# A change to a kernel

A Trainium2 kernel in raw Bass. Each change is traced through the code before it is run; then its result is given, and at the end why.

## The inputs

From the reference program:

~~~python
D_MODEL = 1024
BATCH = 1
SEQ = 256
DEPTH = 1
CHUNK = 64
EPS = 1e-6
ATTN_HEAD_DIM = 64
ATTN_WIDTH = D_MODEL // 2
ATTN_HEADS = ATTN_WIDTH // ATTN_HEAD_DIM
LEFT_CHUNKS = 8
BAND = (LEFT_CHUNKS + 1) * CHUNK
REL_CLIP = 128
N_REL = 2 * REL_CLIP + 1
DN_HEAD_DIM = 128
DN_WIDTH = D_MODEL - ATTN_WIDTH
DN_HEADS = DN_WIDTH // DN_HEAD_DIM
CONV_WIDTH = 4
MIX_WIDTH = ATTN_WIDTH + DN_WIDTH
IN_PROJ_WIDTH = 3 * ATTN_WIDTH + 4 * DN_WIDTH + 2 * DN_HEADS
PEER_HEADS = 8
PEER_KEY_DIM = 256
PEER_HALF = PEER_KEY_DIM // 2
N_KEYS = 128
N_EXPERTS = N_KEYS * N_KEYS
PEER_TOPK = 16
PEER_BLOCK = 128
HG_HEADS = 8
HG_DK = 128
HG_DV = 128
HG_KEY_WIDTH = HG_HEADS * HG_DK
HG_WIDTH = HG_HEADS * HG_DV
SB_HEADS = 16
SB_DH = 64
SB_WIDTH = SB_HEADS * SB_DH
SB_BLOCK = 128
FF_HIDDEN = (8 * D_MODEL + 3 * 256 - 1) // (3 * 256) * 256
IN_SPLITS = (HG_KEY_WIDTH, HG_KEY_WIDTH, HG_WIDTH, HG_WIDTH, SB_WIDTH, SB_WIDTH, SB_WIDTH, D_MODEL, D_MODEL)
IN_WIDTH = sum(IN_SPLITS)
def setup_inputs(seed=0):
    out = dict(first_inputs(seed))
    for name, value in second_inputs(seed + 1).items():
        if name != "x":
            out[name + "_2"] = value
    return out
def setup_inputs(seed=0):
    import zlib
    import numpy as np
    out = dict(_drawn_inputs(seed))
    spreads = {}
    factors = {'norm1_gain': 5.356,
     'attn_q_gain': 8.0,
     'attn_k_gain': 8.0,
     'attn_out_gain': 23.629,
     'dn_a_log': 3.118,
     'dn_out_gain': 7.685,
     'norm2_gain': 10.959,
     'peer_query_gain': 13.057,
     'norm1_gain_2': 3.928,
     'hg_out_norm_2': 107.8,
     'sb_q_norm_2': 40.235,
     'sb_k_norm_2': 36.854,
     'norm2_gain_2': 14.806}
    for name, (base, spread) in spreads.items():
        noise = np.random.default_rng([zlib.crc32(name.encode()), seed]).standard_normal(out[name].shape)
        drawn = base * np.exp(spread * noise) if base else spread * noise
        out[name] = jnp.asarray(drawn.astype(out[name].dtype))
    for name, factor in factors.items():
        out[name] = (out[name] * factor).astype(out[name].dtype)
    return out
~~~

## The kernel

This version passes the check below. Parts that the changes do not touch are left out, as marked.

~~~python
from contextlib import ExitStack
import concourse.bass as bass
from concourse import mybir
F32 = mybir.dt.float32
F32R = mybir.dt.float32r
U32 = mybir.dt.uint32
ALU = mybir.AluOpType
ACT = mybir.ActivationFunctionType
AX = mybir.AxisListType.X
P = 128
D = 1024
KT = D // P
S = 256
TT = S // P
EPS = 1e-6
NEG = -1e30
SLOTS = 4
SLOT = 2048
# ... lines 19 to 21 left out
O_CONST = 0
# ... lines 23 to 27 left out
O_RING = O_W_LO + BUFFERS * UNIT
O_R = O_RING + SLOTS * SLOT
O_PICKS = O_R + P * S
O_ONE = O_PICKS + 3 * S + 640
O_ST = O_ONE + 2048
# ... lines 33 to 37 left out
    def add(self, count, source, cols, turned=False):
# ... lines 39 to 53 left out
        start, _, source, cols, _, _, _ = seg
# ... lines 55 to 80 left out
    def __init__(self, eng, sem, done=0):
        self.eng, self.sem, self.done = eng, sem, done
# ... lines 83 to 86 left out
class Pieces:
# ... lines 88 to 91 left out
    def __getitem__(self, key):
        _, k, tokens = key
        return self.piece(k)[:, k if k < 2 else (k + 2) % 4, tokens]
def build(nc, A, out):
    with ExitStack() as ctx:
        lead = ctx.enter_context(nc.sbuf_tensor("lead", [P, O_R], F32))
        mem = ctx.enter_context(nc.sbuf_tensor("mem", [P, WORDS - O_R], F32))
        mem_base = nc.sbuf_base - 4 * WORDS
        ps = ctx.enter_context(nc.psum_tensor("ps", [P, 8, 512], F32))
# ... lines 101 to 107 stand in the diff
        def lasting_sem(name):
            return ctx.enter_context(nc.semaphore(name))
        def sem(name):
            stage_sems.append(nc.alloc_semaphore(name))
            return stage_sems[-1]
# ... lines 113 to 116 left out
        def at(off, *shape):
            n = 1
            for s in shape:
                n *= s
            v = lead[:, off:off + n] if off < O_R else mem[:, off - O_R:off - O_R + n]
            if len(shape) == 2:
                v = v.rearrange("p (a b) -> p a b", b=shape[1])
            elif len(shape) == 3:
                v = v.rearrange("p (a b c) -> p a b c", b=shape[1], c=shape[2])
            return v
        def wide(ap, n):
            return ap.unsqueeze(2).to_broadcast([ap.shape[0], ap.shape[1], n])
# ... lines 129 to 135 left out
        iota = at(O_CONST + 896, P)
        zeros = at(O_CONST + 1024, P)
        eps = at(O_CONST + 1152, 1)
        tiny = at(O_CONST + 1160, 160)
# ... lines 140 to 156 left out
        landed = [lasting_sem(f"landed{i}") for i in range(SLOTS)]
        hi_ready, lo_ready = lasting_sem("hi_ready"), lasting_sem("lo_ready")
        unit_used, mod_used = lasting_sem("unit_used"), lasting_sem("mod_tile_used")
# ... lines 160 to 200 left out
        def split_hi(act, n, g, u, rounds):
# ... lines 202 to 204 left out
            act.copy(w_hi[g % BUFFERS], st.words(n, u * UNIT, UNIT)).then_inc(hi_ready, 1)
        def split_lo(dve, n, g, u, rounds):
            dve.wait_ge(hi_ready, rounds * (UPC * SLOTS) + (g + 1))
            dve.tensor_tensor(w_lo[g % BUFFERS], st.words(n, u * UNIT, UNIT), w_hi[g % BUFFERS].bitcast(F32),
                              ALU.subtract).then_inc(lo_ready, 1)
# ... lines 210 to 216 left out
        def product_group(pe, c, g, rounds, kind, left, norm=None):
# ... lines 218 to 269 left out
        def transposes(pe, pairs):
            for o, i in pairs:
                last = pe.transpose(o, i, ident[0:i.shape[0], 0:i.shape[0]])
            return last
        def turn_rows(pe, rows, s_t, b0=0):
            for q in range(4):
                transposes(pe, [(psf[:, b0 * 512 + (k * TT + tt) * P:b0 * 512 + (k * TT + tt + 1) * P],
                                 rows[:, tt, k * P:(k + 1) * P])
                                for k in (2 * q, 2 * q + 1) for tt in range(TT)]).then_inc(s_t, 1)
        def turned_hi(act, s_t, s_hi, b0=0, o_hi=O_X_HI):
            for q in range(4):
                act.wait_ge(s_t, b0 + q + 1)
                act.copy(atr(o_hi, KT * S)[:, q * 512:(q + 1) * 512], ps[:, b0 + q, :]).then_inc(s_hi, 1)
        def turned_lo(dve, s_hi, s_lo, b0=0, o_hi=O_X_HI, o_lo=O_X_LO):
            for q in range(4):
                dve.wait_ge(s_hi, b0 + q + 1)
                hi, lo = (atr(o, KT * S)[:, q * 512:(q + 1) * 512] for o in (o_hi, o_lo))
                dve.tensor_tensor(lo, ps[:, b0 + q, :], hi.bitcast(F32), ALU.subtract).then_inc(s_lo, 1)
# ... lines 288 to 305 left out
        O_B = O_A + TT * D
# ... lines 307 to 318 left out
        s_fill = [lasting_sem(f"fill_loaded{i}") for i in range(FILLS)]
        gate_turned = at(O_R + 4 * D, P)[0:KT]
        s_mod = lasting_sem("mod_tile_done")
# ... lines 322 to 354 left out
        def load_gate(eng, row):
            eng.wait_ge(s_grow, 16)
            eng.dma_start(row, gate_rows.to_broadcast([P, D])).then_inc(s_grow, 16)
        def norm_roots(act, rows, src, s_sq, s_src=None):
            for tt in range(TT):
                if s_src is not None:
                    act.wait_ge(s_src, tt + 1)
                act.activation(rows[:, tt, :], src[:, tt, :], ACT.Square, accum_out=tiny[:, tt:tt + 1]).then_inc(s_sq, 1)
# ... lines 363 to 366 left out
        class Norm:
            def __init__(self, tag, rows, src, scale, shift=None, full=None, bank0=4):
                self.bank0 = bank0
                self.rows, self.src, self.scale, self.shift, self.full = rows, src, scale, shift, full
                (self.s_inv, self.s_h, self.s_t, self.s_full, self.s_hi, self.s_lo) = (sem(f"{tag}_{n}") for n in (
                    "inverse", "rows", "transposed", "full", "hi", "lo"))
            def inverse(self, dve):
                dve.reciprocal(tiny[:, 4:6], tiny[:, 2:4]).then_inc(self.s_inv, 1)
                dve.wait_ge(self.s_inv, 1)
                dve.tensor_scalar(self.rows[:, 0, :], self.src[:, 0, :], tiny[:, 4:5], None, ALU.mult).then_inc(self.s_h, 1)
            def other_row(self, act):
                act.wait_ge(self.s_inv, 1)
                act.activation(self.rows[:, 1, :], self.src[:, 1, :], ACT.Identity, scale=tiny[:, 5:6]).then_inc(self.s_h, 1)
# ... lines 380 to 384 left out
            def hi(self, act, q):
                act.wait_ge(self.s_t, q + 1)
# ... lines 387 to 433 left out
        class Turn:
# ... lines 435 to 437 left out
            def inverse(self, dve):
# ... lines 439 to 443 left out
            def pair(self, v, q):
# ... lines 445 to 458 left out
        HA, DA = 8, 64
# ... lines 460 to 463 left out
        O_BT = O_B + 4096 + 6144
# ... lines 465 to 484 left out
        with nc.Block() as block:
# ... lines 486 to 502 left out
            def _(pool):
# ... lines 504 to 507 left out
                for m, op, fill, base, pattern, mult in (
# ... lines 509 to 511 left out
                    step(pool.affine_select(out=m, in_=m, compare_op=op, fill=fill, base=base,
                                            pattern=[[pattern, P]], channel_multiplier=mult))
                pool.iota(iota, pattern=[[1, P]], base=0, channel_multiplier=0,
                          allow_small_or_imprecise_dtypes=True).then_inc(s_const, 1)
# ... lines 516 to 747 left out
        def level_masks(pool, masks, levels, sem_steps, flip):
            step = Steps(pool, sem_steps)
            step(pool.memset(masks, 0.0))
            for i in range(levels):
# ... lines 752 to 755 left out
                step(pool.affine_select(out=v, in_=v, compare_op=ALU.is_ge, fill=0.0, base=-lo,
                                        pattern=[[-2 * s_, P // (2 * s_)], [0, s_]], channel_multiplier=1))
                step(pool.affine_select(out=v, in_=v, compare_op=ALU.is_ge, fill=0.0, base=lo + s_ - 1,
                                        pattern=[[2 * s_, P // (2 * s_)], [0, s_]], channel_multiplier=-1))
# ... lines 760 to 783 left out
        s_tr, s_ev_v, s_ev_a, s_sc, s_diff, s_exp, s_pt, s_ptv, s_o, s_osq, s_ostd, s_dv = (
# ... lines 785 to 788 left out
        s_gpre, s_ge, s_gl, s_g, s_gcm, s_ln, s_root = (sem("dn_" + n) for n in (
            "gate_sum", "gate_exp", "gate_ln", "gate", "cumulated", "norm_ln", "norm_roots"))
        with nc.Block() as block:
            @block.sync
            def _(sp):
                sp.dma_start(dn_par[:, 0:4], A["dn_a_log"].to_broadcast([P, 4])).then_inc(s_par_dn, 16)
                sp.dma_start(dn_par[:, 4:8], A["dn_dt_bias"].to_broadcast([P, 4])).then_inc(s_par_dn, 16)
                sp.dma_start(dn_gain, A["dn_out_gain"].to_broadcast([P, P])).then_inc(s_gain_dn, 16)
# ... lines 797 to 805 left out
            def _(dve):
# ... lines 807 to 817 left out
                for half in range(2):
                    hs = slice(half * 4, half * 4 + 4)
# ... lines 820 to 832 left out
                for b in range(6):
                    dve.wait_ge(s_pt, b + 1)
# ... lines 835 to 842 left out
                dve.tensor_copy(g_wide, wide(g_, P)).then_inc(s_g, 1)
                dve.wait_ge(s_ge, 3)
# ... lines 845 to 848 left out
                dve.tensor_tensor(fit, strict_low.unsqueeze(1).to_broadcast([P, U, P]), wide(beta_, P), ALU.mult).then_inc(s_fit, 1)
# ... lines 850 to 863 left out
            def _(act):
# ... lines 865 to 871 left out
                act.activation(tmp_, tmp_, ACT.Exp, scale=-1.0).then_inc(s_ge, 1)
                act.wait_ge(s_par_dn, 32)
                act.activation(dn_par[:, 8:12], dn_par[:, 0:4], ACT.Exp).then_inc(s_ge, 1)
                act.activation(by_tile(beta_), ab[:, :, 0, :], ACT.Exp, scale=-1.0).then_inc(s_ge, 1)
# ... lines 876 to 888 left out
                act.wait_ge(s_ge, 1)
                act.activation(tmp_, tmp_, ACT.Ln, bias=1.0).then_inc(s_gl, 1)
                for i in range(2):
                    act.wait_ge(s_ssum, i + 1)
                    act.activation(qk_roots[:, i, :], psf[:, 2560:3584], ACT.Ln, bias=eps).then_inc(s_ln, 1)
                for i in range(2):
                    act.wait_ge(s_ln, i + 1)
                    act.activation(qk_roots[:, i, :], qk_roots[:, i, :], ACT.Exp, scale=-0.5).then_inc(s_root, 1)
# ... lines 897 to 900 left out
            def _(pe):
# ... lines 902 to 910 left out
                def products(half):
                    def product(n, second):
                        hd = 4 * half + n
                        rows = slice(hd % 2 * DA, hd % 2 * DA + DA)
# ... lines 915 to 944 left out
                for b in range(6):
# ... lines 946 to 951 left out
                    transposes(pe, [(ps[:, prob_bank[b], j * P:(j + 1) * P],
                                     prob[:, (4 * b + j) // 3, (4 * b + j) % 3 * P:(4 * b + j) % 3 * P + P])
                                    for j in range(4)]).then_inc(s_pt, 1)
# ... lines 955 to 969 left out
                for u in range(U):
                    mm = pe.matmul(psf[:, 2560 + u * P:2560 + (u + 1) * P], g_wide[:, u, :], upper, start=True, stop=True)
# ... lines 972 to 981 left out
        wT = at(O_X_LO, HD, P)
        kdec = at(O_X_LO + 512, HD, P)
        assert O_C + 8 * 1024 <= WORDS
# ... lines 985 to 990 stand in the diff
        with nc.Block() as block:
            @block.sync
            def _(sp):
                for h in range(2):
                    sp.dma_start(gate_bias[h * 64:h * 64 + 1, :].rearrange("o (k p) -> o k p", p=P),
                                 A["b_ada"][:, 2 * KT + 4 * h:2 * KT + 4 * h + 4].rearrange("p (o k) -> o k p", o=1))\
                        .then_inc(s_gbias, 16)
# ... lines 998 to 1003 stand in the diff
                pool.affine_select(out=DT, in_=DT, compare_op=ALU.is_ge, fill=0.0, base=0, pattern=[[0, U], [1, P]],
# ... lines 1005 to 1010 stand in the diff
                act.activation(Dm, Dm, ACT.Exp).then_inc(s_dexp, 1)
                act.activation(DT, DT, ACT.Exp).then_inc(s_dexp, 1)
                act.activation(egk_[:, 0:HD], egk_[:, 0:HD], ACT.Exp).then_inc(s_gexp, 1)
                act.wait_ge(s_tk, 1)
                act.wait_ge(s_beg, 1)
                kt = psf[:, 2048:3072].rearrange("p (u t) -> p u t", t=P)
# ... lines 1017 to 1022 left out
            def _(dve):
                step = Steps(dve, s_dv)
                step(dve.tensor_tensor(Dm, wide(gc_, P), gcB, ALU.subtract))
                dve.tensor_scalar(DT, Dm, -1.0, 0.0, ALU.mult, ALU.min).then_inc(s_diff, 1)
                dve.wait_ge(s_diff, 1)
                dve.tensor_tensor(egk_[:, 0:HD], gcB[:, 0:HD, P - 1], gc_[:, 0:HD], ALU.subtract)
# ... lines 1029 to 1032 left out
                dve.tensor_copy(T, unit_blocks.to_broadcast([P, U, HP]))
                dve.tensor_copy(TI, unit_blocks.to_broadcast([P, U, HP]))
# ... lines 1035 to 1037 left out
                gram = psf[:, 0:1024].rearrange("p (u t) -> p u t", t=P)
                for rows, cols in ends:
                    dve.tensor_tensor(L[rows, :, :], gram[rows, :, cols], Dm[rows, :, cols], ALU.mult)
# ... lines 1041 to 1045 left out
                dve.tensor_tensor(AT, psf[:, 1024:2048].rearrange("p (u t) -> p u t", t=P), DT, ALU.mult).then_inc(s_L, 1)
# ... lines 1047 to 1067 left out
        (s_u, s_ue, s_uT, s_w, s_wT, s_st, s_ste, s_wS, s_vn, s_o, s_oe, s_std, s_dv) = (sem("delta_" + n) for n in (
            "u", "u0_copied", "u1_copied", "w", "w_copied", "state", "state_copied", "w_state", "v_new", "out",
            "out_sums", "out_std", "steps"))
        with nc.Block() as block:
# ... lines 1072 to 1089 left out
            def _(pe):
# ... lines 1091 to 1137 left out
                mm.then_inc(s_st, 1)
# ... lines 1139 to 1160 left out
            def _(act):
                act.activation(conv[:, 8:12, :], conv[:, 8:12, :], ACT.Silu).then_inc(s_silu, 1)
                act.copy(gate_row, ps[:, 7, :]).then_inc(s_silu, 1)
                for i in range(1, 6):
                    for a in range(2):
# ... lines 1166 to 1168 left out
                        act.copy(XC[:, 4 * a:4 * a + 4, :], ps[:, a, 0:256].rearrange("p (u t) -> p u t", t=HP)).then_inc(s_xe, 1)
                    if i == 1:
                        for tt in range(TT):
                            act.activation(at(O_C + 8 * 1024 + 128, 512), mix[:, tt, 0:512], ACT.Square,
                                           accum_out=tiny[:, 128 + tt:129 + tt]).then_inc(s_osq, 1)
                            act.wait_ge(s_osq, tt + 1)
                        act.activation(tiny[:, 130:132], tiny[:, 128:130], ACT.Sqrt, bias=eps, scale=1.0 / 512).then_inc(s_ostd, 1)
# ... lines 1176 to 1182 left out
                act.copy(XL[0:HP, :, :], ps[0:HP, 0, :].rearrange("p (u t) -> p u t", t=HP)).then_inc(s_xe, 1)
                for rows, cols in ends:
                    act.copy(TI_all[rows, :, cols], TI[rows, :, :]).then_inc(s_diag, 1)
                act.wait_ge(s_w, 1)
                act.copy(wT, ps[:, 2, :].rearrange("p (u t) -> p u t", t=P)).then_inc(s_wT, 1)
                act.wait_ge(s_st, 1)
                act.copy(state, ps[:, 3, :].rearrange("p (u t) -> p u t", t=P)).then_inc(s_ste, 1)
# ... lines 1190 to 1203 left out
            def _(dve):
                step = Steps(dve, s_dv)
                for i in range(6):
                    for a in range(2):
# ... lines 1208 to 1214 left out
                        dve.tensor_tensor(v, v, half_columns(ps[:, 4 + a, 0:256], i, 1), ALU.subtract).then_inc(s_T, 1)
# ... lines 1216 to 1237 left out
                dve.tensor_tensor(vnew[:, HD:U, :], vnew[:, HD:U, :], ps[:, 4, :].rearrange("p (u t) -> p u t", t=P),
                                  ALU.subtract).then_inc(s_vn, 1)
# ... lines 1240 to 1309 left out
        def product_rows(tt, j=0):
# ... lines 1311 to 1337 left out
        NH, KD, NK, TOP = 8, 256, 128, 16
        acts = at(O_R, P, S)
        CLEAR = 83
        O_Q = O_R + CLEAR * S
        qT = at(O_Q - 2 * NH * S, 2 * NH, S)
        qrows = at(O_Q, TT, NH * KD)
        score = at(O_Q, TT * 2 * NH, NK)
        O_K = O_Q + TT * NH * KD
# ... lines 1346 to 1348 left out
        O_V = O_K + 768
        best = at(O_V, TT * 2 * NH, TOP)
        best_at = at(O_V + 512, TT * 2 * NH, TOP)
        best_ix = at(O_V + 1024, TT * 2 * NH, TOP)
        picked = at(O_V + 1536, TT * NH, TOP)
        picked_at = at(O_V + 1792, TT * NH, TOP)
        O_M = O_V + 2048
        cand = at(O_M, TT * NH, TOP * TOP)
        part_of = at(O_M + 4096, 2, P)
        part_u = at(O_M + 4352, 2, P)
        assert O_M + 4608 <= O_R + P * S
        pickT = at(O_PICKS, 3, S)
        (s_ld, s_qa, s_qv, s_sq, s_std, s_qn, s_kt, s_kto, s_t, s_tv, s_ta, s_sc, s_scv, s_sca, s_dv) = (
            sem("query_" + n) for n in (
                "params", "rows_act", "rows_dve", "squares", "std", "normed", "keys_transposed", "keysT", "transposed",
                "qT_dve", "qT_act", "scores", "scores_dve", "scores_act", "steps"))
        norm2 = Norm("norm2", h, x, norm_scale, norm_shift, at(O_P1, KT, S))
        with nc.Block() as block:
# ... lines 1367 to 1370 left out
            def _(sp):
                sp.dma_start(x_spill, at(O_R, TT * D)).then_inc(s_sp, 16)
                sp.dma_start(keys[:, 0, :], A["peer_sub_keys_1"][0]).then_inc(s_ld, 16)
                sp.dma_start(keys[:, 1, :], A["peer_sub_keys_2"][0]).then_inc(s_ld, 16)
# ... lines 1375 to 1380 stand in the diff
                for c in range(4):
                    if c >= 2:
                        pe.wait_ge(s_qv, c - 1)
                        pe.wait_ge(s_qa, c - 1)
# ... lines 1385 to 1389 left out
                for b in range(8):
# ... lines 1391 to 1397 left out
                    transposes(pe, [(ps[:, b, (u % 2) * S + tt * P:(u % 2) * S + (tt + 1) * P],
                                     qrows[:, tt, u * P:(u + 1) * P])
                                    for u in (2 * b, 2 * b + 1) for tt in range(TT)]).then_inc(s_t, 1)
# ... lines 1401 to 1410 left out
            def _(dve):
# ... lines 1412 to 1433 left out
                for b in range(0, 8, 2):
                    dve.wait_ge(s_t, b + 1)
                    dve.tensor_copy(qT[:, 2 * b:2 * b + 2, :], ps[:, b, :].rearrange("p (a t) -> p a t", t=S)).then_inc(s_tv, 1)
                for b in range(0, 8, 2):
                    dve.wait_ge(s_sc, b + 1)
                    dve.tensor_copy(score[:, 4 * b:4 * b + 4, :], ps[:, b, :].rearrange("p (a t) -> p a t", t=P)).then_inc(s_scv, 1)
            @block.scalar
            def _(act):
                def roots(c):
                    act.wait_ge(s_qa, c + 1)
                    act.wait_ge(s_qv, c + 1)
                    for i in range(4):
                        tt, hd, n = i // 2, 2 * c + i % 2, 4 * c + i
                        act.activation(at(O_Q - 4096 + n * KD, KD), qrows[:, tt, hd * KD:(hd + 1) * KD], ACT.Square,
                                       accum_out=tiny[:, n:n + 1]).then_inc(s_sq, 1)
                    act.wait_ge(s_sq, 4 * c + 4)
                    act.activation(tiny[:, 32 + 4 * c:36 + 4 * c], tiny[:, 4 * c:4 * c + 4], ACT.Sqrt, bias=eps,
# ... lines 1451 to 1455 left out
                split_groups(act, split_hi, 4, n_query, 4, lambda c: act.copy(
                    qrows[:, 1, c * 512:(c + 1) * 512], ps[:, c % 2 * 4 + 1, :]).then_inc(s_qa, 1), beside, AHEAD)
                roots(3)
                for b in range(1, 8, 2):
                    act.wait_ge(s_t, b + 1)
                    act.copy(qT[:, 2 * b:2 * b + 2, :], ps[:, b, :].rearrange("p (a t) -> p a t", t=S)).then_inc(s_ta, 1)
                for b in range(1, 8, 2):
# ... lines 1463 to 1481 stand in the diff
        (s_xsum, s_xsq, s_ld, s_rd0, s_rd1, s_pr, s_ah, s_al, s_rows, s_udv) = (sem("up_" + n) for n in (
            "x_rows", "x_squares", "x_loaded", "acts_loaded0", "acts_loaded1", "weights", "weights_hi", "weights_lo",
            "rows_done", "steps"))
        s_rd = (s_rd0, s_rd1)
        s_late, s_gate, s_gt, s_gtc, s_grow = (sem(n) for n in (
            "late_tiles_loaded", "gate_column", "gate_turned", "gate_turned_out", "gate2_row"))
        x_back = at(O_R + TT * D, TT, D)
        got = [at(o, 1024) for o in (O_ONE, O_ST)]
        UG = P // 4
        expert_sems = retired()
        a_hi, a_lo = ([atr(first, 1024)] + [atr(rest + q % 2 * 1024, 1024) for q in range(1, UG)]
                      for first, rest in ((O_ONE + 1024, O_X_HI), (O_PICKS, O_X_LO)))
        with nc.Block() as block:
# ... lines 1495 to 1500 stand in the diff
            def _(sp):
                st.issue(sp, n_up[0] + 24)
                sp.wait_ge(s_pr, 12)
                for i in range(KT):
                    load_late(sp, i)
                    st.issue(sp, n_up[0] + 26 + 2 * i)
                st.issue(sp, n_in2a[0])
                sp.wait_ge(s_pr, 10)
                sp.dma_start(at(O_R + TT * D, TT * D), x_spill).then_inc(s_ld, 16)
# ... lines 1510 to 1524 stand in the diff
                    for k in range(KT):
                        u = KT * c + k
                        await_unit(pe, g0 + u, 0)
                        parts = [w[(g0 + u) % BUFFERS] for w in (w_hi, w_lo)]
                        for m in range(4):
                            ms = slice(m * P, (m + 1) * P)
                            for i, (a, b) in enumerate(((0, 0), (0, 1), (1, 0))):
                                mm = pe.matmul(ps[:, c % 2 * 2 + m // 2, m % 2 * S:(m % 2 + 1) * S], parts[a][:, ms],
# ... lines 1533 to 1552 stand in the diff
                    await_unit(pe, g1 + i, 0)
                    half(i, 0)
                    half(i, 1).then_inc(unit_used, 1)
# ... lines 1556 to 1562 left out
                for i in range(2 * P - 4, 2 * P):
                    half(i, 1).then_inc(unit_used, 1)
            @block.scalar
# ... lines 1566 to 1619 stand in the diff
            def _(dve):
                step = Steps(dve, s_dv)
                u32 = lambda ap: ap.bitcast(U32)
                def top16(values, top, where, rows):
                    for r in rows:
                        one = dve.max(top[:, r, 0:8], values[:, r, :])
                        yield
                    step(one)
                    for r in rows:
                        one = dve.max_index(u32(where[:, r, 0:8]), top[:, r, 0:8], values[:, r, :])
                        yield
                    step(one)
                    for r in rows:
                        one = dve.match_replace(values[:, r, :], top[:, r, 0:8], values[:, r, :], -3.0e38)
                        yield
                    step(one)
                    for r in rows:
                        one = dve.max(top[:, r, 8:16], values[:, r, :])
                        yield
                    step(one)
                    for r in rows:
# ... lines 1641 to 1723 stand in the diff
                for i in range(1, 2 * P):
                    split_lo(dve, n1 + i // UPC, g1 + i, i % UPC, 0)
                    q = i // 8
# ... lines 1727 to 1732 left out
                    if i == 8 * 28 + 4:
                        gates = mod_cols[:, 5 * KT:6 * KT]
                        dve.wait_ge(s_mod, 4 * KT)
                        dve.tensor_tensor(gates, gates, mod_bias[:, 5 * KT:6 * KT], ALU.add).then_inc(s_gate, 1)
# ... lines 1737 to 1741 left out
                for tt in range(TT):
# ... lines 1743 to 1746 left out
                    step(dve.tensor_tensor(x[:, tt, :], psf[:, 2048 + tt * D:2048 + (tt + 1) * D], gate2, ALU.mult))
                    dve.tensor_tensor(x[:, tt, :], x[:, tt, :], x_back[:, tt, :], ALU.add).then_inc(s_xsum, 1)
        O_F = O_R + TT * D
# ... lines 1750 to 1792 left out
        (s_d, s_e, s_z, s_m, s_p, s_dv, s_cross, s_o, s_oc, s_osq, s_ostd, s_oinv, s_gate) = (
            sem("hgrn_" + n) for n in (
                "exponents", "exps", "scaled", "level_product", "level_taken", "steps", "cross_copied", "out", "out_copied",
                "out_squares", "out_std", "out_inverse", "out_gate"))
# ... lines 1797 to 1802 left out
        with nc.Block() as block:
# ... lines 1804 to 1993 left out
            def _(dve):
# ... lines 1995 to 1997 left out
                def inputs(u):
                    if u == 6:
# ... lines 2000 to 2004 left out
                        dve.tensor_tensor(lbT[:, 1, :], lbT[:, 1, :], lbT[:, 2, :], ALU.subtract).then_inc(s_lm, 1)
# ... lines 2006 to 2071 left out
                def normed(i):
# ... lines 2073 to 2504 left out
~~~

## The check

Each version is built for the chip and then run in the instruction-level simulator with its race detector on. The run must end, and the outputs must be finite and agree with the reference within bounds. A version can fail by a data race, a semaphore race, a deadlock, NaN or inf, wrong values, a read of memory that it has not written, or a refusal by the build. The simulator fills memory that was never written with NaN and refuses most reads of bytes that still belong to an earlier tile.

## Change 1, to the kernel above

~~~diff
--- before.py
+++ after.py
@@ -101,7 +101,7 @@
         psf = ps[:, :, :].rearrange("p b n -> p (b n)")
         ctx.enter_context(nc.allow_non_contiguous_dma(reason="short rows of small parameters"))
         x_spill = nc.dram_tensor("x_spill", (P, TT * D), F32, kind="Internal").ap()
-        act_spill = nc.dram_tensor("act_spill", (P, P * S), F32, kind="Internal").ap()
+        gate_table = nc.dram_tensor("gate_table", (P, P * S), F32, kind="Internal").ap()
         gate_rows = nc.dram_tensor("gate_rows", (1, D), F32, kind="Internal").ap()
         rel_ext = nc.dram_tensor("rel_ext", (8, 384), F32, kind="Internal").ap()
         stage_sems = []
@@ -985,6 +985,8 @@
         Cm = [at(O_H + i * 512, U, HP) for i in range(4)]
         state = at(O_X_HI, HD, P)
         qgT = at(O_X_HI + 512, HD, P)
+        blank = at(O_BT, 1024)
+        s_blank, s_cleared = sem("gate_blank_zeroed"), lasting_sem("gate_table_cleared")
         (s_zero, s_gbias, s_gexp, s_diff, s_dexp, s_beg, s_tk, s_kk, s_L, s_dv) = (sem("dn_" + n) for n in (
             "inverse_cleared", "gate_bias_loaded", "gate_exps", "differences", "decays", "beta_decay",
             "k_transposed", "grams", "lower", "steps"))
@@ -998,6 +1000,7 @@
                 load_fills(sp, PE_SUMS[0] + FILLS + 1, PE_SUMS[1] + FILLS)
             @block.gpsimd
             def _(pool):
+                pool.memset(blank, 0.0).then_inc(s_blank, 1)
                 pool.memset(TI_all[HP:P, :, 0:HP], 0.0).then_inc(s_zero, 1)
                 pool.wait_ge(s_zero, 1)
                 pool.wait_ge(s_dexp, 2)
@@ -1005,6 +1008,10 @@
                                    channel_multiplier=-1).then_inc(s_upper, 1)
             @block.scalar
             def _(act):
+                act.wait_ge(s_blank, 1)
+                for i in range(4):
+                    act.dma_start(gate_table[:, i * 8192:(i + 1) * 8192].rearrange("p (a b) -> p a b", b=1024),
+                                  blank.unsqueeze(1).to_broadcast([P, 8, 1024])).then_inc(s_cleared, 16)
                 act.activation(eg_, gc_, ACT.Exp).then_inc(s_gexp, 1)
                 act.activation(qgT, gcB[:, HD:U, :], ACT.Exp).then_inc(s_gexp, 1)
                 act.wait_ge(s_diff, 2)
@@ -1375,6 +1382,7 @@
                 sp.dma_start(q_gain, A["peer_query_gain"].to_broadcast([P, KD])).then_inc(s_ld, 16)
                 st.issue(sp, n_down[0] + SLOTS)
                 sp.wait_ge(s_sp, 16)
+                sp.wait_ge(s_cleared, 64)
             @block.tensor
             def _(pe):
                 norm2.turn(pe)
@@ -1463,19 +1471,26 @@
                     act.wait_ge(s_sc, b + 1)
                     act.copy(score[:, 4 * b:4 * b + 4, :], ps[:, b, :].rearrange("p (a t) -> p a t", t=P)).then_inc(s_sca, 1)
         query_sems = retired()
-        GT = 4
-        NB4 = S // GT
-        GATE0 = 20
-        slots = [8 * c + u for c in range(GATE0, 31) for u in (1, 2, 3, 5, 6, 7)][:NB4]
-        slot_of = {u: b for b, u in enumerate(slots)}
-        one1 = [at(O_ONE + i * GT * P, GT, P) for i in range(2)]
-        one2 = [at(O_ONE + 1024 + i * GT * P, GT, P) for i in range(2)]
-        staged = at(O_ST, 1024)
-        G = at(O_R, P, S)
-        pick = lambda i, t, n=1: at(O_PICKS + i * S + t, n)
-        (s_G, s_st, s_route, s_dv, s_e, s_gn, s_t, s_pt, s_o1, s_o2, s_gm, s_ge) = (sem("experts_" + n) for n in (
-            "gelu", "acts_stored", "routed", "steps", "exp", "normed", "picks_transposed", "picksT", "onehot1",
-            "onehot2", "gate_product", "gate_out"))
+        PAIRS = NH // 2
+        GROUPS_R = TT * PAIRS
+        GU = 24
+        picks = [at(O_PICKS, 2 * P), at(O_PICKS + 2 * P, 2 * P)]
+        token = at(O_PICKS + 4 * P, TT)
+        low_ix = at(O_PICKS + 4 * P + 64, 2, TOP)
+        full_ix = at(O_PICKS + 4 * P + 96, 2, TOP)
+        eq = at(O_ONE, 4 * TOP, TOP)
+        part_u = at(O_ONE + 1024, 4, TOP)
+        part_of = at(O_ONE + 1088, 4, TOP)
+        found = at(O_ONE + 1152, 4, TOP)
+        acts = at(O_R, P * S)
+        def gate_cols(r):
+            c = (r % TT * NH + r // TT * 2) * TOP
+            return slice(c, c + 2 * TOP)
+        read_by = {20: 1, 21: 5, 22: 7, 23: 7, 24: 8}
+        cells = bass.AP(gate_table.tensor, 0, [[1, P * P * S], [1, 1]])
+        (s_G, s_tok, s_route, s_dv, s_e, s_gn) = (sem("experts_" + n) for n in (
+            "gelu", "tokens", "routed", "steps", "exp", "gates"))
+        s_put = [sem(f"experts_scattered{tt}") for tt in range(TT)]
         n0, g0 = n_down
         DG = P // 4
         n1, g1 = n_up
@@ -1495,6 +1510,18 @@
             @block.gpsimd
             def _(pool):
                 nc.clear_and_free_semaphores(query_sems)
+                pool.iota(token, pattern=[[P, TT]], base=0, channel_multiplier=1,
+                          allow_small_or_imprecise_dtypes=True).then_inc(s_tok, 1)
+                for hd in range(NH):
+                    for tt in range(TT):
+                        pool.wait_ge(s_gn, TT * (hd // 2) + tt + 1)
+                        if hd:
+                            pool.wait_ge(s_put[tt], 16 * TOP * hd)
+                        for j in range(TOP):
+                            c = (tt * NH + hd) * TOP + j
+                            pool.indirect_dma_start(
+                                out=cells, out_offset=bass.IndirectOffsetOnAxis(ap=picks[0][:, c:c + 1].bitcast(U32), axis=0),
+                                in_=picks[1][:, c:c + 1], in_offset=None, compute_op=ALU.add).then_inc(s_put[tt], 16)
                 store_gate(pool)
                 load_gate(pool, gate2)
             @block.sync
@@ -1510,15 +1537,6 @@
                 st.issue(sp, n_in2a[0] + SLOTS)
             @block.tensor
             def _(pe):
-                def gates(b):
-                    pe.wait_ge(s_o1, b + 1)
-                    pe.wait_ge(s_o2, b + 1)
-                    if b >= 4:
-                        pe.wait_ge(s_ge, b - 3)
-                    for j in range(GT):
-                        mm = pe.matmul(ps[:, 4 + b % 4, j * P:(j + 1) * P], one1[b % 2][:, j, :], one2[b % 2][:, j, :],
-                                       start=True, stop=True)
-                    mm.then_inc(s_gm, 1)
                 for c in range(DG):
                     if c >= 2:
                         pe.wait_ge(s_G, c - 1)
@@ -1533,20 +1551,12 @@
                                                (x_hi, x_lo)[b][:, k, :], start=k == 0 and i == 0 and m % 2 == 0,
                                                stop=k == KT - 1 and i == 2, skip_group_check=True)
                         mm.then_inc(unit_used, 1)
-                        if u == KT * GATE0 - 2:
-                            pe.wait_ge(s_gn, 1)
-                            transposes(pe, [(psf[:, 2048 + (i * TT + tt) * P:2048 + (i * TT + tt + 1) * P],
-                                             pickT[:, i, tt * P:(tt + 1) * P])
-                                            for i in range(3) for tt in range(TT)]).then_inc(s_t, 1)
-                        if u in slot_of:
-                            gates(slot_of[u])
                 def half(i, tt):
                     tile, c = divmod(i, 2)
                     q = tile // 4
                     ts = slice(tile % 4 * S + tt * P, tile % 4 * S + (tt + 1) * P)
                     return three(pe, ps[:, 4 + 2 * tt + c, :], [v[q][:, ts] for v in (a_hi, a_lo)],
                                  [w[(g1 + i) % BUFFERS] for w in (w_hi, w_lo)], tile == 0, tile == P - 1)
-                pe.wait_ge(s_ge, NB4)
                 for i in range(2 * P - 4):
                     if i % 8 == 0:
                         pe.wait_ge(s_al, i // 8 + 1)
@@ -1566,54 +1576,45 @@
             def _(act):
                 def gelu(c):
                     act.wait_ge(unit_used, used_value(g0 + KT * c + 7))
-                    if c:
-                        act.wait_ge(s_st, 16 * c)
-                    act.activation(staged, psf[:, c % 2 * 1024:(c % 2 + 1) * 1024], ACT.Gelu).then_inc(s_G, 1)
-                def store(c):
-                    act.wait_ge(s_G, c + 1)
-                    act.dma_start(act_spill[:, c * 1024:(c + 1) * 1024], staged).then_inc(s_st, 16)
-                def load_acts(q):
+                    if c in read_by:
+                        act.wait_ge(s_route, read_by[c])
+                    act.activation(acts[:, c * 1024:(c + 1) * 1024], psf[:, c % 2 * 1024:(c % 2 + 1) * 1024], ACT.Gelu)\
+                        .then_inc(s_G, 1)
+                def load_gates(q):
                     if q >= 2:
                         act.wait_ge(s_al, q - 1)
-                    act.dma_start(got[q % 2], act_spill[:, q * 1024:(q + 1) * 1024]).then_inc(s_rd[q % 2], 16)
+                    act.dma_start(got[q % 2], gate_table[:, q * 1024:(q + 1) * 1024]).then_inc(s_rd[q % 2], 16)
                 def weights_hi(q):
                     act.wait_ge(s_pr, q + 1)
                     if q >= 2:
                         act.wait_ge(unit_used, used_value(g1 + 8 * q - 9))
                     act.copy(a_hi[q], got[q % 2]).then_inc(s_ah, 1)
-                def gate_out(b):
-                    act.wait_ge(s_gm, b + 1)
-                    act.copy(G[:, :, b * GT:(b + 1) * GT],
-                             ps[:, 4 + b % 4, :].rearrange("p (t i) -> p i t", i=P)).then_inc(s_ge, 1)
                 for u in range(KT * DG):
                     split_hi(act, n0 + u // UPC, g0 + u, u % UPC, 0)
                     if u % 8 == 3 and u > 8:
                         gelu(u // 8 - 1)
-                    if u % 8 == 4 and u > 8:
-                        store(u // 8 - 1)
-                    if u == KT * GATE0 - 5:
-                        act.wait_ge(s_route, 1)
-                        act.activation(pickT[:, 2, :], pickT[:, 2, :], ACT.Exp).then_inc(s_e, 1)
-                    if u - 5 in slot_of:
-                        gate_out(slot_of[u - 5])
+                    if u % GU == GU - 1 and u // GU < GROUPS_R:
+                        r = u // GU
+                        act.wait_ge(s_route, r + 1)
+                        v = picks[1][:, gate_cols(r)]
+                        act.activation(v, v, ACT.Exp).then_inc(s_e, 1)
                     if u == KT * DG - 5:
-                        act.wait_ge(s_gm, NB4)
-                        load_acts(0)
+                        for tt in range(TT):
+                            act.wait_ge(s_put[tt], 16 * TOP * NH)
+                        load_gates(0)
                 weights_hi(0)
                 for i in range(3):
                     split_hi(act, n1, g1 + i, i, 0)
                 gelu(DG - 1)
-                store(DG - 1)
                 for i in range(3, 2 * P):
                     split_hi(act, n1 + i // UPC, g1 + i, i % UPC, 0)
                     q = i // 8
                     if i == 3:
-                        act.wait_ge(s_st, 16 * DG)
-                        load_acts(1)
+                        load_gates(1)
                     if i % 8 == (3 if q else 6) and q + 1 < UG:
                         weights_hi(q + 1)
                     if i % 8 == 7 and q + 2 < UG:
-                        load_acts(q + 2)
+                        load_gates(q + 2)
                 load_roots(act)
                 norm_roots(act, h, x, s_xsq, s_xsum)
             @block.vector
@@ -1641,83 +1642,91 @@
                         one = dve.max_index(u32(where[:, r, 8:16]), top[:, r, 8:16], values[:, r, :])
                         yield
                     step(one)
-                def routing():
-                    yield from top16(score, best, best_at, range(TT * 2 * NH))
-                    step(dve.tensor_copy(best_ix, u32(best_at)))
+                def routing(r):
+                    hp, tt = divmod(r, TT)
+                    rows = range(tt * 16 + 4 * hp, tt * 16 + 4 * hp + 4)
+                    rs, hs = slice(rows[0], rows[0] + 4), slice(tt * NH + 2 * hp, tt * NH + 2 * hp + 2)
+                    yield from top16(score, best, best_at, rows)
+                    step(dve.tensor_copy(best_ix[:, rs, :], u32(best_at[:, rs, :])))
+                    for n in range(2):
+                        a, b = best[:, rows[0] + 2 * n, :], best[:, rows[0] + 2 * n + 1, :]
+                        one = dve.tensor_tensor(cand[:, hs.start + n, :].rearrange("p (a b) -> p a b", b=TOP), wide(a, TOP),
+                                                b.unsqueeze(1).to_broadcast([P, TOP, TOP]), ALU.add)
+                        yield
+                    step(one)
+                    yield from top16(cand, picked, picked_at, range(hs.start, hs.stop))
+                    at_ = u32(picked_at[:, hs, :])
+                    halves_u = u32(part_u).rearrange("p (h f) j -> p h f j", f=2)
+                    dve.tensor_scalar(halves_u[:, :, 0, :], at_, 4, None, ALU.logical_shift_right)
+                    one = dve.tensor_scalar(halves_u[:, :, 1, :], at_, 15, None, ALU.bitwise_and)
                     yield
-                    for tt in range(TT):
-                        for hd in range(NH):
-                            a = best[:, tt * 16 + 2 * hd, :]
-                            b = best[:, tt * 16 + 2 * hd + 1, :]
-                            one = dve.tensor_tensor(cand[:, tt * NH + hd, :].rearrange("p (a b) -> p a b", b=TOP), wide(a, TOP),
-                                                    b.unsqueeze(1).to_broadcast([P, TOP, TOP]), ALU.add)
-                            yield
                     step(one)
-                    yield from top16(cand, picked, picked_at, range(TT * NH))
-                    for tt in range(TT):
-                        at_ = u32(at(O_V + 1792 + tt * P, P))
-                        step(dve.tensor_scalar(u32(part_u[:, 0, :]), at_, 4, None, ALU.logical_shift_right))
-                        step(dve.tensor_scalar(u32(part_u[:, 1, :]), at_, 15, None, ALU.bitwise_and))
-                        step(dve.tensor_copy(part_of, u32(part_u)))
+                    one = dve.tensor_copy(part_of, u32(part_u))
+                    yield
+                    step(one)
+                    one = dve.tensor_tensor(eq, wide(part_of.rearrange("p r j -> p (r j)"), TOP),
+                                            iota[:, 0:TOP].unsqueeze(1).to_broadcast([P, 4 * TOP, TOP]), ALU.is_equal)
+                    for _ in range(3):
                         yield
-                        eq = at(O_M, P, TOP)
-                        for half in range(2):
-                            step(dve.tensor_tensor(eq, wide(part_of[:, half, :], TOP),
-                                                   iota[:, 0:TOP].unsqueeze(1).to_broadcast([P, P, TOP]), ALU.is_equal))
-                            for _ in range(5):
-                                yield
-                            for hd in range(NH):
-                                e3 = eq[:, hd * TOP:(hd + 1) * TOP, :]
-                                ix = best_ix[:, tt * 16 + 2 * hd + half, :]
-                                one = dve.tensor_tensor(e3, e3, ix.unsqueeze(1).to_broadcast([P, TOP, TOP]), ALU.mult)
-                                yield
-                            step(one)
-                            step(dve.tensor_reduce(pickT[:, half, tt * P:(tt + 1) * P], eq, AX, ALU.add))
-                            for _ in range(5):
-                                yield
-                        pk = picked[:, tt * NH:(tt + 1) * NH, :]
-                        step(dve.tensor_tensor(pickT[:, 2, tt * P:(tt + 1) * P].rearrange("p (h j) -> p h j", j=TOP), pk,
-                                               pk[:, :, 0:1].to_broadcast([P, NH, TOP]), ALU.subtract))
-                    dve.drain().then_inc(s_route, 1)
-                def gated_onehots(b):
-                    if b >= 2:
-                        dve.wait_ge(s_gm, b - 1)
-                    for j in range(GT):
-                        one = dve.tensor_scalar(one1[b % 2][:, j, :], iota, pick(0, b * GT + j), None, ALU.is_equal)
-                    one.then_inc(s_o1, 1)
-                    for j in range(GT):
-                        one = dve.tensor_scalar(one2[b % 2][:, j, :], iota, pick(1, b * GT + j), pick(2, b * GT + j),
-                                                ALU.is_equal, ALU.mult)
-                    one.then_inc(s_o2, 1)
+                    step(one)
+                    e4 = eq.rearrange("p (r j) a -> p r j a", j=TOP)
+                    one = dve.tensor_tensor(e4, e4, best_ix[:, rs, :].unsqueeze(2).to_broadcast([P, 4, TOP, TOP]), ALU.mult)
+                    for _ in range(3):
+                        yield
+                    step(one)
+                    one = dve.tensor_reduce(found.rearrange("p r j -> p (r j)"), eq, AX, ALU.add)
+                    for _ in range(3):
+                        yield
+                    step(one)
+                    pair = found.rearrange("p (h f) j -> p h f j", f=2)
+                    dve.wait_ge(s_tok, 1)
+                    one = dve.tensor_scalar(low_ix, pair[:, :, 1, :], float(S), token[:, tt:tt + 1], ALU.mult, ALU.add)
+                    yield
+                    step(one)
+                    one = dve.scalar_tensor_tensor(out=full_ix, in0=pair[:, :, 0, :], scalar=float(P * S), in1=low_ix,
+                                                   op0=ALU.mult, op1=ALU.add)
+                    yield
+                    step(one)
+                    dve.tensor_copy(u32(picks[0][:, gate_cols(r)]), full_ix.rearrange("p h j -> p (h j)"))
+                    pk = picked[:, hs, :]
+                    dve.tensor_tensor(picks[1][:, gate_cols(r)].rearrange("p (h j) -> p h j", j=TOP), pk,
+                                      pk[:, :, 0:1].to_broadcast([P, 2, TOP]), ALU.subtract).then_inc(s_route, 1)
+                def gates(r):
+                    dve.wait_ge(s_e, r + 1)
+                    v = picks[1][:, gate_cols(r)].rearrange("p (h j) -> p h j", j=TOP)
+                    total, inverse = tiny[:, 2 * r:2 * r + 2], tiny[:, 32 + 2 * r:34 + 2 * r]
+                    one = dve.tensor_reduce(total, v, AX, ALU.add)
+                    yield
+                    step(one)
+                    one = dve.reciprocal(inverse, total)
+                    yield
+                    step(one)
+                    dve.tensor_tensor(v, v, wide(inverse, TOP), ALU.mult).then_inc(s_gn, 1)
                 def weights(q):
                     dve.wait_ge(s_rd[q % 2], 16 * (q // 2 + 1))
+                    dve.wait_ge(s_G, q + 1)
                     dve.tensor_tensor(got[q % 2], got[q % 2], at(O_R + q * 1024, 1024), ALU.mult).then_inc(s_pr, 1)
                 def weights_lo(q):
                     dve.wait_ge(s_ah, q + 1)
                     dve.tensor_tensor(a_lo[q], got[q % 2], a_hi[q].bitcast(F32), ALU.subtract).then_inc(s_al, 1)
-                route = routing()
                 for u in range(KT * DG):
                     if u == KT * DG - 1:
-                        dve.wait_ge(s_ge, NB4)
                         weights(0)
                     split_lo(dve, n0 + u // UPC, g0 + u, u % UPC, 0)
-                    for _ in range(3 if u % 4 == 3 else 2):
-                        next(route, None)
-                    if u == KT * GATE0 - 6:
-                        for _ in route:
-                            pass
-                    if u == KT * GATE0 - 3:
-                        dve.wait_ge(s_e, 1)
-                        g3 = pickT[:, 2, :].rearrange("p (a j) -> p a j", j=TOP)
-                        step(dve.tensor_reduce(tiny[:, 0:16], g3, AX, ALU.add))
-                        step(dve.reciprocal(tiny[:, 16:32], tiny[:, 0:16]))
-                        dve.tensor_tensor(g3, g3, wide(tiny[:, 16:32], TOP), ALU.mult).then_inc(s_gn, 1)
-                    if u == KT * GATE0 + 1:
-                        dve.wait_ge(s_t, 1)
-                        dve.tensor_copy(at(O_PICKS, 3 * S), psf[:, 2048:2048 + 3 * S]).then_inc(s_pt, 1)
-                        dve.wait_ge(s_pt, 1)
-                    if u - 2 in slot_of:
-                        gated_onehots(slot_of[u - 2])
+                    r, v = divmod(u, GU)
+                    if r < GROUPS_R:
+                        if v == 0:
+                            route = routing(r)
+                        for _ in range(3 if v % 2 else 2):
+                            next(route, None)
+                        if v == GU - 3:
+                            for _ in route:
+                                pass
+                    if 1 <= r <= GROUPS_R:
+                        if v == 1:
+                            gate = gates(r - 1)
+                        if 1 <= v <= 3:
+                            next(gate, None)
                 weights_lo(0)
                 step = Steps(dve, s_udv)
                 split_lo(dve, n1, g1, 0, 0)
~~~

### Trace

1. Hunks in order.
- H1: DRAM `act_spill` becomes `gate_table`, [128, 32768].
- H2: `blank = at(O_BT, 1024)`, semaphores `s_blank`, lasting `s_cleared`.
- H3: pool memsets `blank`, +1 on `s_blank`.
- H4: act waits on `s_blank`, four DMAs into `gate_table`, +16 each on `s_cleared`.
- H5: sp waits `s_cleared` 64 in the query block.
- H6: new views `picks`, `token`, `low_ix`, `full_ix`, `eq`, `part_u`, `part_of`, `found`, `acts`; `read_by`, `cells`, `s_tok`, `s_put[tt]`.
- H7: pool iota and 256 indirect scatter-adds into `cells`.
- H8 and H9: PE loses `gates` (banks 4 to 7), the pick transposes and waits on `s_o1`, `s_o2`, `s_ge`, `s_gn`.
- H10: act writes gelu into `acts`, Exp per group, `load_gates`; `store`, `s_st` and the `s_gm` wait go.
- H11: DVE `routing(r)`, `gates(r)`, `weights` gains a wait on `s_G`.

2. Clearing the table. The memset signals `s_blank` before act issues. Four DMAs of 8×1024 words cover 32768 columns. The source repeats, which the Trainium skill's "DMA: Bandwidth & Descriptors" allows for a source. `sp.wait_ge(s_cleared, 64)` is the full count, one block ahead of the scatters. Other users of `O_BT` while those DMAs fly stand in lines left out, so that point stays open.

3. Counts. PAIRS = 4, GROUPS_R = 8, GU = 24. Group r has hp = r // 2, tt = r % 2. `gate_cols(0)` = 0:32, r=1 gives 128:160, r=2 gives 32:64, r=7 gives 224:256. Pool reads c = (tt·8+hd)·16+j after `s_gn` ≥ 2·(hd//2)+tt+1 = r+1. For hd=7, tt=1: wait 8, columns 240:256, inside group 7. The index copy carries no increment, but the later DVE instructions behind it raise `s_route` and `s_gn`, and the Trainium skill's "PSUM — Partial Sum Buffer" gives the VectorE queue as strict FIFO. Covered.

4. Generators. `routing` is drained at v = 21 (u = 24r+21). Act's Exp comes at u = 24r+23 after `s_route` r+1. `gates(r)` runs at u = 24(r+1)+1..3: three `next` calls give reduce, reciprocal, multiply. For r=7, u = 193..195, divmod gives 8 ≤ GROUPS_R. DVE's wait on `s_e` at u = 24r+25 is met, since act's `split_hi` up to 24r+23 needs only earlier `split_lo`. No cycle forms.

5. Scatter index. full = i1·32768 + i2·256 + token, at most 2^22 − 1, exact in fp32. That is partition i1, column i2·256 + t, the layout [i1, i2, t] the old `G` had. `token[p, tt]` = 128·tt + p, so the 128 indices of one DMA differ. Pool may accumulate by DMA. `token` is read after `dve.wait_ge(s_tok, 1)`.

6. Can two accumulating DMAs in flight hit one cell? Sixteen DMAs of one head and tile hold distinct (a, b) picks per token, hence distinct experts. The other tile has other tokens. Heads may share an expert, and `pool.wait_ge(s_put[tt], 16 * TOP * hd)` holds each head back: 256, 512, up to 1792, each equal to everything issued so far on that semaphore. Act's 2048 is the final total. So actual addresses are ordered and no wait can be met by a partial set. Whether the detector tracks the whole `cells` pattern or the real indices, the Trainium skill does not say.

7. Does gelu overwrite routing data? Chunk c covers O_R + 1024c onward. O_Q = 83·256 = 21248, so `score` (4096 words) runs 21248..25344, row n at 21248 + 128n. Groups read rows: r0 0–3, r1 16–19, r2 4–7, r3 20–23, r4 8–11, r5 24–27, r6 12–15, r7 28–31. Chunk 20 ends at 21504: rows 0–1, needs 1. Chunk 21: rows 2–9, needs 5. Chunk 22: rows 10–17, needs 7. Chunk 23: rows 18–25, needs 6, given 7. Chunk 24: rows 26–31, needs 8. All match `read_by`. O_V = 25344 + 768 = 26112 lies in chunk 25 and `cand` beyond it; act has passed the wait for 8 by then. gelu(24) is issued at u = 203, after route 7 ends at u = 189.

8. `O_ONE` holds `eq` (0:1024), which is also `got[0]`; `part_u`, `part_of`, `found` (1024:1216) lie under `a_hi[0]`. `load_gates(0)` at u = 251 follows `s_put` = 2048, which follows `s_gn` 8, after all routing. `a_lo[0]` at `O_PICKS` (0:1024) overwrites `picks`, `token`, `low_ix`, `full_ix` (up to 640); it waits `s_ah` 1, behind `s_pr` 1, `s_rd[0]`, and thus the finished scatters. `got[1]` at `O_ST` has no earlier user printed in this block. `weights(0)` needs `s_G` 1, `weights(31)` needs 32, given by `gelu(DG - 1)`. Ordered throughout.

9. DVE neighbours inside one group. `Steps` lines are left out; its use reads as increment then wait. The two shift/and writes are disjoint. Each write-to-read pair up to `full_ix` has `step(one)`. In `gates` the reduce and reciprocal are stepped, and `tiny[:, 0:16]`, `tiny[:, 32:48]` are disjoint.

10. The tail across groups. `dve.tensor_copy(u32(picks[0]...), full_ix)` has no step; the subtract only increments `s_route`, which DVE never waits on directly. The next write of `full_ix` comes in group r+1, many steps later and behind the `s_e` wait at v = 1, which follows act's wait on `s_route`. The steps of `gates(r-1)` interleave with a pending `step(one)`: an older instruction then gets a later count, while each wait follows at once. At v=0 of group r the first two `max` issue, at v=1 two more and the step, then `max_index`; `gates` then steps its own. Whether the builder minds a late `then_inc` is not printed; increments could fire in a different order from their numbering. At v=1 the reduce is pending; at v=2 routing issues two `max_index` without a step, then `gates` steps the reduce (n). At v=3 routing issues the fourth `max_index`, steps it (n+1) and waits, while the reciprocal, issued earlier, receives its increment afterwards (n+2).

11. Testing that. v=1: three calls: max, max, then step and `max_index` 1. v=2: `max_index` 2, 3; gates: step(reduce) waits n, reciprocal issued. v=3: call one issues `max_index` 4, call two runs `step(one)` waiting n+1, then `match_replace` on row 0. The reciprocal, earlier in the queue, later gets +1 on `s_dv` and brings it to n+1 first. The wait is thus met by the reciprocal, not by `max_index` 4 (row 3), nor does it cover it. `match_replace` rows 0, 1 overwrite values read by `max_index` 1, 2, which precede the reciprocal; the gates step then waits n+2 before row 3. So the data happen to be safe, and each count is still reached in one fixed queue order.

12. Weighing. No fault is certain. The riskiest access is the scatter-add, closed by `pool.wait_ge(s_put[tt], 16 * TOP * hd)`; the swapped counts of step 11 and `O_BT` remain lesser risks. The version is expected to pass.

Verdict before the run: it passes the check (chance of passing: 62 in 100).

### Result

The version failed with a data race.

~~~text
RaceCondition: Serialization hazard (Pool instruction with Q7 core 4 writing SBUF partitions 64-79 then Pool instruction with Q7 core 0 writing SBUF partitions 64-79): the earlier instruction is Pool instruction #49 and engine Pool is only synchronized with Pool instructions through #48 when the current instruction issues; two Q7 cores both reading, or both writing, the same 16 SBUF partitions at the same time can corrupt data and hang the Pool engine (seen on trn2 hardware). Make the Pool engine wait for the earlier instruction's completion before it issues the current one.
Earlier instruction:
I-1697 :  PL Memset out=[dt.float32@mem_set+30856:[[37248, 128], [1, 1024]]] mode=Const constant=0  update:S[gate_blank_zeroed]++1
Current instruction:
I-1698 :  PL Memset out=[dt.float32@mem_set+2408072:[[37248, 64], [128, 8], [1, 64]]] mode=Const constant=0  update:S[dn_inverse_cleared]++1
~~~

## Trying a fix

The message names two Pool memsets. Instruction #49, I-1697, clears `blank` on 128 partitions and raises `gate_blank_zeroed`; I-1698 clears `TI_all[HP:P, :, 0:HP]` on 64 partitions, its offset 2408072 being 64 rows of 37248 plus 24200. Q7 cores count from the operand's start partition, so core 4 writes partitions 64-79 for #49 and core 0 writes them for I-1698. Pool is synchronized only through #48, because the change put the `blank` memset directly ahead of the other with no wait. The columns are disjoint, but the partitions are shared. A repair can make Pool wait for `s_blank` between them. The existing `s_zero` wait already guards the later `affine_select`, and the added `iota` precedes only DMAs behind waits.

~~~diff
--- before.py
+++ after.py
@@ -1002,4 +1002,5 @@
             def _(pool):
                 pool.memset(blank, 0.0).then_inc(s_blank, 1)
+                pool.wait_ge(s_blank, 1)
                 pool.memset(TI_all[HP:P, :, 0:HP], 0.0).then_inc(s_zero, 1)
                 pool.wait_ge(s_zero, 1)
~~~

`s_blank` gets its only increment from the memset just ahead, so the new wait is always met and no cycle can form; it orders #49 before the `TI_all` memset. The count stays 1, and no space is added. What can still fail was hidden behind this stop: other users of `O_BT` in lines left out, and the sixteen scatter-adds in flight together over the whole of `cells`, which a check by pattern could report as a race. Chance of passing: 60 in 100.

The patched version passed the check.

The run confirms the cause and the cure: the new wait orders the two memsets, giving up only their overlap. Nothing is undone, and no other printed Pool pair needs it: the iota is followed by DMAs behind `s_gn`, itself behind `dve.wait_ge(s_tok, 1)`. "sixteen scatter-adds in flight together" counts one tile: `s_put[tt]` holds each tile apart, so these waits alone would let 32 be. The patched version was not run on a chip.

## Why change 1 failed

The deciding rule comes from the message: two Q7 cores must not both write, or both read, the same 16 partitions at once; here the columns were disjoint. The Trainium skill's "GPSIMD Engine Reference" says consecutive Pool instructions are no barrier between the cores. Before the change the `TI_all` memset came first in its block, likely ordered by the block boundary. On trn2, whether the two cores meet depends on timing.

The trace in hindsight. Step 2 fell short at "The memset signals `s_blank` before act issues." The sentence is true, but the step checked only the consumer on another engine and never looked at the next Pool instruction.

The printed code showed the risk. The neighbour writes `TI_all[HP:P, ...]`, and HP is 64, because 256 PSUM columns fill four rows of `XC` with `t=HP`. The passing kernel also makes Pool wait for its own earlier instructions: `pool.wait_ge(s_zero, 1)` stands between the `TI_all` memset and the `affine_select` on `DT`, a view of another name, and `level_masks` uses `step(pool....)`.

Step 3 took VectorE queue order as completion order for the index copy, on the strict FIFO queue that it cites. That copy and the swapped `s_dv` counts of steps 10 and 11 also stand in the patched version, whose pass settles nothing about them for the chip. The numbers of steps 3 to 8 recount correctly. Step 12 expected a pass; it named the scatter-add as the riskiest access and left the two Pool memsets out.

To carry over. When a change inserts a Pool instruction next to another, compare their partition ranges as well as their bytes. If both write or both read, and the ranges overlap but start at different partitions, so that different cores serve the same 16 partitions, check that Pool itself waits for the earlier instruction's completion, on its semaphore, on that of a compute instruction behind it, or on one that another engine raises behind such a wait of its own, or that an explicit drain or the block boundary lies between.
